# A change to a kernel

A Trainium2 kernel in raw Bass. Each change is traced through the code before it is run; then its result is given, and at the end why.

## The inputs

From the reference program:

~~~python
D_MODEL = 1024
BATCH = 1
SEQ = 1024
DEPTH = 2
GRID_W = 64
CTX_LEN = 256
ATT_HEADS = 8
ATT_KV_HEADS = 2
ATT_HEAD_DIM = 64
ATT_WIDTH = ATT_HEADS * ATT_HEAD_DIM
KV_WIDTH = ATT_KV_HEADS * ATT_HEAD_DIM
WINDOW = 128
BLOCK = 128
ROPE_BASE = 10000.0
M_HEADS = 4
M_HEAD_DIM = 128
M_WIDTH = M_HEADS * M_HEAD_DIM
CONV_K = 5
CHUNK = 128
N_DIR = 2
MIX_WIDTH = ATT_WIDTH + M_WIDTH
EPS = 1e-6
SPLIT_SIZES = (ATT_WIDTH, KV_WIDTH, KV_WIDTH, ATT_WIDTH, M_WIDTH, M_WIDTH, M_WIDTH, M_WIDTH, M_WIDTH, N_DIR * M_HEADS, N_DIR * M_HEADS)
IN_COLS = 2 * ATT_WIDTH + 2 * KV_WIDTH + 5 * M_WIDTH + 2 * N_DIR * M_HEADS
DEPTH_2 = 1
MIX_WIDTH_2 = D_MODEL
N_MIXERS = 4
GROUP_WIDTH = MIX_WIDTH_2 // N_MIXERS
ATT_HEADS_2 = 4
ATT_VDIM = GROUP_WIDTH // ATT_HEADS_2
ATT_QK = ATT_VDIM // 2
Q_BLOCK = 128
CONV_WIDTH = 31
CONV_GROUPS = 4
FNET_GROUPS = 4
SGU_CHUNK = 128
SGU_GROUPS = 4
D_FF = 4 * D_MODEL
A_COLS = 3 * GROUP_WIDTH
B_COLS = 2 * GROUP_WIDTH
C_COLS = GROUP_WIDTH
def setup_inputs(seed=0):
    out = dict(first_inputs(seed))
    for name, value in second_inputs(seed + 1).items():
        if name != "x":
            out[name + "_2"] = value
    return out
def setup_inputs(seed=0):
    import zlib
    import numpy as np
    out = dict(_drawn_inputs(seed))
    spreads = {}
    factors = {'norm_g': 4.315, 'conv_b': 24.695, 'sink': 8.0, 'head_g': 5.747}
    for name, (base, spread) in spreads.items():
        noise = np.random.default_rng([zlib.crc32(name.encode()), seed]).standard_normal(out[name].shape)
        drawn = base * np.exp(spread * noise) if base else spread * noise
        out[name] = __import__('jax').numpy.asarray(drawn.astype(out[name].dtype))
    for name, factor in factors.items():
        out[name] = (out[name] * factor).astype(out[name].dtype)
    return out
~~~

## The kernel

This version passes the check below. Parts that the changes do not touch are left out, as marked.

~~~python
from contextlib import ExitStack
import numpy as np
import concourse.bass as bass
from concourse import mybir
F32 = mybir.dt.float32
BF16 = mybir.dt.bfloat16
F16 = mybir.dt.float16
F32R = mybir.dt.float32r
ACT = mybir.ActivationFunctionType
ALU = mybir.AluOpType
AX_X = mybir.AxisListType.X
P = 128
D_MODEL = 1024
KT = D_MODEL // P
SEQ, CTX = 1024, 256
NX, NC = SEQ // P, CTX // P
# ... lines 17 to 19 left out
HEADS, KV, DH = 8, 2, 64
# ... lines 21 to 32 left out
GW = D_MODEL // 4
# ... lines 34 to 36 left out
TERMS = 3 * 32
ROWS2 = TERMS + 2 * NX
# ... lines 39 to 50 left out
def host_constants():
    f = np.float32
    out = {"ident": np.eye(P, dtype=f)}
    rot = np.zeros((P, P), f)
# ... lines 55 to 59 left out
    sel = np.zeros((36, 2 * MH, P), f)
# ... lines 61 to 64 left out
    sel_hl = np.zeros((100, 2 * MH, P), f)
    sel_hl[0:36], sel_hl[64:100] = sel, sel
    out["sel_hl"] = sel_hl
    pick = np.zeros((2, 2, P), f)
    pick[0, 0], pick[1, 1] = 1.0, 1.0
    out["pick"] = pick
    s, t = np.arange(P)[:, None], np.arange(P)[None, :]
    out["tri"] = np.stack([np.where(s <= t, 0.0, BIG), np.where(s >= t, 0.0, BIG)], 1).astype(f)
    half = DH // 2
    inv = (10000.0 ** (-np.arange(0, half, 2, dtype=f) / f(half))).astype(f)
    tok = np.arange(SEQ)
    ang = np.concatenate([np.tile((tok // 64).astype(f)[None] * inv[:, None], (2, 1)),
                          np.tile((tok % 64).astype(f)[None] * inv[:, None], (2, 1))], 0)
    ang = np.tile(ang.astype(f), (2, 1)).astype(np.float64)
    out["cos"], out["sin"] = np.cos(ang).astype(f), np.sin(ang).astype(f)
    q, k = np.arange(P)[:, None], np.arange(WIN)[None, :] - P
    band = np.abs(q - k) <= P
    mask = np.zeros((P, NX, WIN), f)
    for b in range(NX):
        kpos = b * P + k
        mask[:, b] = np.where(band & (kpos >= 0) & (kpos < SEQ), 0.0, -BIG)
    out["wmask"] = mask[:, (0, 1, NX - 1)]
    out["alibi"] = np.abs(np.arange(P)[:, None] - np.arange(P)[None, :]).astype(np.float16)
    slopes = 2.0 ** (-8.0 * (np.arange(4) + 1) / 4)
    tile, pos = np.arange(NX)[:, None], np.arange(SEQ)[None, :]
# ... lines 90 to 98 stand in the diff
    fold = np.zeros((SEQ // 4, SEQ))
    rest, even, odd = n[0:SEQ // 4, None], 2 * np.arange(half // 2 + 1)[None, :], 2 * np.arange(half // 2)[None, :] + 1
    for at, table, freq in ((0, np.cos, even), (257, np.sin, even[:, 1:-1]), (512, np.cos, odd), (768, np.sin, odd)):
        fold[:, at:at + freq.shape[1]] = table(2 * np.pi * ((rest * freq) % SEQ) / SEQ)
    fold[0, 768:] = np.sin(np.pi * odd[0] / 2)
    out["dft_s"] = fold.reshape(2, P, SEQ).transpose(1, 0, 2).astype(f)
    c = np.arange(DH)
    ang = 2 * np.pi * ((c[:, None] * c[None, :]) % DH) / DH
    norm = (SEQ * DH) ** -0.5
    diag = np.eye(P // DH)
    out["dft_c"] = np.stack([np.kron(diag, np.cos(ang) * norm), np.kron(diag, -np.sin(ang) * norm)], 1).astype(f)
    out["mean64"] = np.kron(diag, np.full((DH, DH), 1.0 / DH)).astype(f)
    high, low = np.repeat([1, 1, 0, 0], 32), np.repeat([0, 0, 1, 0], 32)
    rows, four = np.arange(P)[:, None, None], np.arange(4)[None, :, None]
    copy = rows == 32 * four + np.arange(P)[None, None, :] % 32
    rep_q = np.stack([copy * high, copy * low], 2).astype(f)
    copy = rows[:, :, 0] % 32 == np.arange(P)[None, :] % 32
    high, low = np.repeat([1, 0, 1, 0], 32), np.repeat([0, 1, 0, 0], 32)
    out["rep"] = np.concatenate([rep_q, np.stack([copy * high, copy * low], 1).astype(f)[:, None]], 1)
# ... lines 118 to 124 left out
def host_layout(inputs):
    f = np.float32
    def rows(w):
        return w.reshape(w.shape[0] // P, P, w.shape[1]).transpose(1, 0, 2)
    def cols(v):
        v = v.reshape(v.shape[:-1] + (v.shape[-1] // P, P))
# ... lines 131 to 135 left out
    o["wmask"] = (o["wmask"].view(np.uint32) >> 16).astype(np.uint16)
    o["xall"] = np.concatenate([i["x"][0], i["ctx"][0]], 0).reshape(NTILE, P, D_MODEL)
    o["cc"] = np.stack([cols(i["c"][0]), cols(i["c_ctx"])], 2)
    o["w_ada"] = i["w_ada"].reshape(DEPTH, KT, P, 3 * D_MODEL)
    b_ada = np.zeros((DEPTH, P, 2, 512), f)
# ... lines 141 to 144 left out
    o["norm_g"], o["conv_b"], o["head_g"] = cols(i["norm_g"]), cols(i["conv_b"]), cols(i["head_g"])
    o["conv_w"] = cols(i["conv_w"]).transpose(0, 1, 3, 2)
    gate = np.zeros((36, DEPTH, 2), f)
# ... lines 148 to 152 left out
    o["sink"] = spread(i["sink"].reshape(DEPTH, KV, HEADS // KV).transpose(0, 2, 1).reshape(DEPTH, HEADS))
# ... lines 154 to 156 left out
    for w in i["w_in"]:
        aq, ak, av, az, mq, mk, mv, mo, mz, mi, mf, _ = np.split(w, cut, 1)
        for kept, m in zip(w_tm, (mz, mo, mv[:, 0:3 * MD], np.concatenate([mv[:, 3 * MD:], av, mi, mf], 1))):
            kept.append(rows(m))
        q, z = [[np.concatenate([m[:, DH * j:DH * (j + 1)], m[:, DH * (j + 4):DH * (j + 5)]], 1) for j in range(4)] for m in (aq, az)]
        w_ft.append(np.stack([rows(m) for m in [ak] + q + z + sum([np.split(m, 4, 1) for m in (mq, mk)], [])]))
# ... lines 163 to 165 left out
    heads = i["w_out"][:, 0:HEADS * DH].reshape(DEPTH, KV, HEADS // KV, DH, D_MODEL).transpose(0, 2, 1, 3, 4)
    paired = np.concatenate([heads.reshape(DEPTH, HEADS * DH, D_MODEL), i["w_out"][:, HEADS * DH:]], 1)
    o["w_out"] = np.stack([rows(w) for w in paired])
# ... lines 169 to 171 left out
    o["w_uv2"], o["w_v2"] = rows(np.concatenate([hu, hvv], 1)), rows(hv)
    o["w_ft2"] = np.stack([rows(m[:, at:at + P]) for m, at in ((hg, 0), (ha, 0), (hg, P), (ha, P), (hk, 0), (hk, P), (hq, 0), (hq, P), (hc, 0), (hc, P))])
    o["w_out2"] = np.stack([rows(b) for b in np.split(two["w_out"], 2, 1)])
    o["w_up"] = np.stack([rows(b) for b in np.split(two["w_up"], D_FF // FG, 1)])
    o["w_down"] = np.stack([rows(b) for b in np.split(two["w_down"], D_FF // FG, 0)])
# ... lines 177 to 179 left out
    o["dw_w"] = cols(two["conv_dw_w"]).transpose(0, 2, 1)
    for name, src in (("dw_b", "conv_dw_b"), ("cln_g", "conv_ln_g"), ("cln_b", "conv_ln_b"), ("pw_b", "conv_pw_b"), ("fnet_b", "fnet_b")):
        o[name] = cols(two[src])
    o["pw_w"] = rows(two["conv_pw_w"])
    fw = np.zeros((P, 2, P), f)
    for g in range(4):
        at = DH * (g % 2)
        fw[at:at + DH, g // 2, at:at + DH] = two["fnet_w"][g]
    o["fnet_w"] = fw
# ... lines 189 to 192 left out
def build(nc, A, out):
    with ExitStack() as ctx:
        def sb(name, shape, dt=F32):
            return ctx.enter_context(nc.sbuf_tensor(f"{name}_sb", shape, dt))
        ident = sb("ident", [P, P])
        rot = sb("rot", [P, P])
        small = sb("small", [P, SMALL])
        sel = small[0:36, 0:1024].rearrange("p (n m) -> p n m", n=2 * MH)
        tri = sb("tri", [P, 2, P])
        ident_bf = sb("ident_bf", [P, P], BF16)
        cc = sb("cc", [P, KT, 2])
        scc = sb("scc", [P, KT, 32])
        mod = sb("mod", [P, 2, 2 * KT])
        norm_g = sb("norm_g", [P, DEPTH, KT])
        mod_scale = sb("mod_scale", [P, 2, KT])
        pick = small[:, 1024 + 3 * NTILE * 36:][:, 0:2 * P].rearrange("p (v m) -> p v m", v=2)
        gate_rows = small[:, 0:D_MODEL]
        conv_w = sb("conv_w", [P, DEPTH, KT, CONV_K])
        conv_b = sb("conv_b", [P, DEPTH, KT])
        gate_b = sb("gate_b", [36, DEPTH, 2])
        head_g = sb("head_g", [P, DEPTH, MH])
        sink = sb("sink", [P, DEPTH, HEADS])
        neg_sink = sb("neg_sink", [P, DEPTH, HEADS])
        minus_half = sb("minus_half", [P, MH])
        k_scale = sb("k_scale", [P, 1])
        stat = sb("stat", [P, 4, 8])
        cols = small[:, 1024:1024 + 3 * NTILE * 36].rearrange("p (n t r) -> p n t r", n=3, t=NTILE)
        decay_b = sb("decay_b", [P, 2 * MH, NTILE])
        m_state = sb("m_state", [36, 16])
        m_dec = sb("m_dec", [36, NTILE])
        lsum = sb("lsum", [P, 2, HEADS])
        neg_max = sb("neg_max", [P, 2, HEADS])
        row_max = sb("row_max", [P, 2, HEADS])
# ... lines 226 to 232 stand in the diff
        QT, KR, CST, ROWS, TRIG, ROPE, ACC = 26112, 31232, 33920, 36504, 39064, 41112, 42904
        def shaped(v, shape):
            if len(shape) == 1:
                return v
            names = "abcde"[:len(shape)]
            return v.rearrange(f"p ({' '.join(names)}) -> p {' '.join(names)}",
                               **{c: s for c, s in zip(names[1:], shape[1:])})
        def part(at, *shape):
            n = int(np.prod(shape))
            assert at + n <= ARENA, (at, shape)
            return shaped(arena[:, at:at + n], shape)
        def rounded(name, at, *shape):
            n = int(np.prod(shape))
            assert at + n <= ARENA, (at, shape)
            return shaped(nc.alloc_sbuf_tensor_at(f"{name}_sb", [P, n], F32R, offset=arena_at + 4 * at)[:, :], shape)
        def apart(name, at, *shape):
            n = int(np.prod(shape))
            assert at + n <= ARENA, (at, shape)
            return shaped(nc.alloc_sbuf_tensor_at(f"{name}_sb", [P, n], F32, offset=arena_at + 4 * at)[:, :], shape)
        xn_hi, xn_lo = rounded("xn1_hi", XH, KT, NTILE, P), rounded("xn1_lo", XL, KT, NTILE, P)
# ... lines 253 to 258 left out
        tm_raw = [apart(f"tm_raw{b}", TW + 8192 * (b % 2), KT, n) for b, n in enumerate(TM_WIDTH)]
        tm_lo = [rounded(f"tm_lo{b}", TW + 8192 * (b % 2), KT, n) for b, n in enumerate(TM_WIDTH)]
        tm_hi = [rounded(f"tm_hi{b}", TW + 8192 * (b % 2) + 4096, KT, n) for b, n in enumerate(TM_WIDTH)]
        xt = [part(TS + 1024 * u, D_MODEL) for u in range(3)]
        xm = [apart(f"xm{u}", TS + 3072 + 2048 * u, KT, 2 * P) for u in range(2)]
# ... lines 264 to 268 left out
        ft_lo = [rounded(f"ft_lo{u}", TW + 2048 * u, KT, P) for u in range(2)]
        ft_hi = [rounded(f"ft_hi{u}", TW + 2048 * u + 1024, KT, P) for u in range(2)]
# ... lines 271 to 280 left out
        row_hl = [rounded(f"row_hl{n}", ROWS + NTOK * n, NTOK) for n in range(2)]
        sel_raw, sel_hl = part(ROWS + 4 * NTOK, 2 * MH, P), rounded("sel_hl", ROWS + 4 * NTOK, 2 * MH, P)
# ... lines 283 to 285 left out
        q_hl = [[rounded(f"q_hl{u}{g}", XH + 6400 + 1024 * u + 512 * g, 4, P) for g in range(KV)] for u in range(2)]
        az_st = [part(XH + 8704 + 512 * u, 4, P) for u in range(2)]
        k_hi = rounded("k1_hi", XL, P + KV * NTOK)
        k_lo = rounded("k1_lo", KR, P + KV * NTOK)
# ... lines 290 to 299 left out
        w_out, w_out_lo = apart("w_out_raw", QT, KT, D_MODEL), rounded("w_out_lo", QT, KT, D_MODEL)
        w_out_hi = [rounded(f"w_out_hi{n}", at, 4, D_MODEL) for n, at in enumerate((XL, ACC + 2048))]
        att_hi = [rounded(f"att_hi{t}", ROWS + 2560 + 512 * t, 4, P) for t in range(2)]
        att_lo = [rounded(f"att_lo{t}", ROWS + 3584 + 512 * t, 4, P) for t in range(2)]
        mix_hi = [rounded(f"mix_hi{u}", XL + 5120 + 1024 * u, KT, P) for u in range(2)]
        mix_lo = [rounded(f"mix_lo{u}", XL + 7168 + 1024 * u, KT, P) for u in range(2)]
# ... lines 306 to 316 left out
        ps = ctx.enter_context(nc.psum_tensor("ps", [P, 8, 512], F32))
        ps_flat = ps[:, :, :].rearrange("p b n -> p (b n)")
        X2, XNT, YT, W2, M2 = 0, 8192, 16384, 24576, 32768
        x_res = part(X2, NX, D_MODEL)
        xp_hi, xp_lo = rounded("xp_hi", XNT, KT, SEQ), rounded("xp_lo", YT, KT, SEQ)
        y_t = apart("y_t", YT, KT, SEQ)
        nx_s = [part(M2 + 1024 * u, D_MODEL) for u in range(2)]
        uv_raw, uv_lo = apart("uv_raw", ROWS + 1024, KT, 2 * GW), rounded("uv_lo", ROWS + 1024, KT, 2 * GW)
        uv_hi = rounded("uv_hi", W2 + 4096, KT, 2 * GW)
        g_row, x_first = apart("g_row", ROWS + 5120, D_MODEL), apart("x_first", ACC + 7336, D_MODEL)
        v_raw, v_lo, v_hi = part(W2 + 4096, KT, GW), rounded("v_lo", W2 + 4096, KT, GW), rounded("v_hi", W2 + 6144, KT, GW)
        f2_raw = [part(W2 + 2048 * u, KT, P) for u in range(2)]
        f2_lo = [rounded(f"f2_lo{u}", W2 + 2048 * u, KT, P) for u in range(2)]
        f2_hi = [rounded(f"f2_hi{u}", W2 + 2048 * u + 1024, KT, P) for u in range(2)]
        sig = [part(M2 + 1024 * u, SEQ) for u in range(2)]
        v_sq = part(M2 + 2048, NX, GW)
        dw_acc = part(M2 + 4096, 2, SEQ)
        z_pad = part(M2 + 6144, 2, SEQ + DW_K - 1)
        z_flat = part(M2 + 6144, 2, SEQ)
        c2_t = part(M2 + 8256, 2, SEQ)
        uv_tm = part(M2 + 10304, NX, 2 * GW)
        v2_tm = part(M2 + 14400, NX, GW)
        o_sq = apart("o_sq", M2 + 14400, 2, SEQ)
# ... lines 340 to 346 stand in the diff
        rep_raw = part(W2 + 6144, 5, 2, P)
        rep = rounded("rep", W2 + 6144, 5, 2, P)
        rep_q, rep_k = rep[:, 0:4], rep[:, 4]
        HALF = SEQ // 2
        QUAR = SEQ // 4
        dft_s = part(YT + 2048, 2, SEQ)
        c_sum, c_diff = part(M2 + 16448, 2, HALF), part(M2 + 17472, 2, HALF)
        folded = part(M2, 4, 2, QUAR)
        turned = part(YT + 6144, 2, QUAR + 1)
        u_tm = part(M2 + 2048, 4, 2, 2, P)
        odd = [apart(f"odd{j}", M2 + 16448 + 512 * j, HALF) for j in range(2)]
        wo_raw = [apart(f"wo_raw{c}", at, KT, 512) for c, at in enumerate((XNT, W2))]
        wo_lo = [rounded(f"wo_lo{c}", at, KT, 512) for c, at in enumerate((XNT, W2))]
        wo_hi = [rounded(f"wo_hi{c}", at + 4096, KT, 512) for c, at in enumerate((XNT, W2))]
        y_lo, y_hi = rounded("y_lo", YT, KT, SEQ), rounded("y_hi", M2 + 8256, KT, SEQ)
        nx_s2 = [part(M2 + 16448 + 1024 * u, D_MODEL) for u in range(2)]
        xn2_hi, xn2_lo = rounded("xn2_hi", M2 + 8256, KT, SEQ), rounded("xn2_lo", YT, KT, SEQ)
        w_up = [part(M2 + 4096 * u, KT, FG) for u in range(2)]
        w_up_hi = [rounded(f"w_up_hi{u}", M2 + 4096 * u + 2048, KT, FG) for u in range(2)]
        w_up_lo = [rounded(f"w_up_lo{u}", M2 + 4096 * u, KT, FG) for u in range(2)]
        w_down, w_down_hi = part(W2, FG // P, D_MODEL), rounded("w_down_hi", W2 + 2048, FG // P, D_MODEL)
        w_down_lo = rounded("w_down_lo", W2, FG // P, D_MODEL)
        w_last = part(M2, FG // P, D_MODEL)
        w_last_hi, w_last_lo = [w.rearrange("p k n -> p (k n)").rearrange("p (k n) -> p k n", k=FG // P) for w in (w_up_hi[0], w_up_lo[0])]
        h_at = (W2 + 4096, XNT)
        h_raw = [part(at, FG // P, SEQ) for at in h_at]
        h_hi = [rounded(f"h_hi{u}", at + 2048, FG // P, SEQ) for u, at in enumerate(h_at)]
        h_lo = [rounded(f"h_lo{u}", at, FG // P, SEQ) for u, at in enumerate(h_at)]
# ... lines 375 to 382 stand in the diff
        lam_s = sb("lam_s", [P, 2])
        sub_g = sb("sub_g", [P, 1])
        at2 = 0
        def small_part(*shape):
            nonlocal at2
            n = int(np.prod(shape))
# ... lines 389 to 394 left out
        slope = small_part(4 * P // 2).bitcast(F16).rearrange("p (h q) -> p h q", h=4)
        pw_w, fnet_w, dft_c = small_part(2, GW), small_part(2, P), small_part(2, P)
# ... lines 397 to 414 left out
        def first_block_layer(l, block, sems):
# ... lines 416 to 434 left out
            ada_after = ada_sems("after", 2) if l < DEPTH - 1 else None
# ... lines 436 to 504 left out
            def _(sp):
# ... lines 506 to 520 left out
                def modulation():
                    def load_block(first):
                        at, to = slice(4 * first, 4 * first + 4), (tm_w[0], tm_w_end)[first]
# ... lines 524 to 671 left out
            def _(pe):
# ... lines 673 to 685 left out
                def ada_turn(s, rows, bank):
                    pe.wait_ge(s["row"], 1)
                    for f in range(4):
                        mm = pe.transpose(ps[:, bank, f * P:(f + 1) * P], rows[:, f * P:(f + 1) * P], ident[:, :])
# ... lines 690 to 798 left out
                def attention(l):
# ... lines 800 to 802 left out
                    def scores(s, b, u, h, n_win):
# ... lines 804 to 815 left out
                        ctx = slice(P + g * NTOK + SEQ, P + (g + 1) * NTOK)
# ... lines 817 to 869 left out
                    last = layer_tiles(l) - 1
                    values(last, 3, WIN if last < NX else 0)
                    spread_inverse(last, last % 2)
# ... lines 873 to 1013 left out
            def _(dve):
# ... lines 1015 to 1024 left out
                def rows_of(s, of, rows, bias, bank):
                    dve.wait_ge(s["b_ld"], 16)
                    dve.wait_ge(s["use"], KT)
                    dve.tensor_tensor(rows, ps[:, bank, :], bias[:, 0, :], ALU.add).then_inc(s["row"], 1)
# ... lines 1029 to 1037 left out
                def gate_rows_of(s, bias, bank):
                    dve.wait_ge(s["use"], 2 * KT)
                    for j in range(2):
                        at = slice(32 * j, 32 * j + 2)
# ... lines 1042 to 1049 left out
                def low_piece(n):
                    at = slice(2 * n, 2 * n + 2)
# ... lines 1052 to 1151 left out
                def rope(l, r, n, u, dest, ctx_dest):
                    if ctx_dest is not None:
                        dve.wait_ge(ft_ev[l], n + 1)
                        for at, rows in ctx_dest:
                            dve.tensor_copy(at, cst[u][rows, SEQ:NTOK])
# ... lines 1157 to 1160 left out
                    for at, rows in dest:
                        ins = dve.tensor_tensor(at, rope_a[u][rows, :], rope_b[u][rows, :], ALU.add)
                    ins.then_inc(ft_rope[l], 1)
                def gate_scans(l):
# ... lines 1165 to 1167 left out
                    fwd, bwd = slice(0, MH), slice(32, 32 + MH)
# ... lines 1169 to 1218 left out
                def ft(l):
# ... lines 1220 to 1222 left out
                    halves = [slice(g * DH, (g + 1) * DH) for g in range(KV)]
                    everything = slice(0, P)
# ... lines 1225 to 1251 left out
                    for n in range(3):
                        dve.wait_ge(g_tr[l], n + 1)
                        dve.tensor_copy(cols[:, n].rearrange("p t r -> p (t r)"), ps[:, n, 0:36 * NTILE]).then_inc(g_cols[l], 1)
                    dve.wait_ge(g_tr[l], 4)
                    dve.tensor_copy(decay_b[:, :, :].rearrange("p n j -> p (n j)"), ps[:, 3, 0:2 * MH * NTILE]).then_inc(g_cols[l], 1)
                def attention(l):
# ... lines 1258 to 1307 left out
                    def rows(g):
                        return slice(g * DH, (g + 1) * DH)
                    def split_keys(g):
                        own, other, at = rows(g), rows(1 - g), slice(P + g * NTOK, P + (g + 1) * NTOK)
# ... lines 1312 to 1326 left out
                    last = layer_tiles(l) - 1
                    invert(last, last % 2)
                    gate_out(last, last % 2)
                    divide(last)
                def mlstm(l):
# ... lines 1332 to 1339 left out
                    def before(n, d, tile):
# ... lines 1341 to 1344 left out
                        a_col = cols[:, 0].rearrange("p t r -> p (t r)")
# ... lines 1346 to 1362 left out
                    def denominators(n, d, tile):
# ... lines 1364 to 1370 left out
                        ch(dve, dve.tensor_tensor(den[:, d, 2, :], den[:, d, 1, :], cols[:, 2, tile, 32 * d:32 * d + MH], ALU.max))
# ... lines 1372 to 1460 left out
            def _(act):
# ... lines 1462 to 1466 left out
                def high_piece(n):
                    at = slice(2 * n, 2 * n + 2)
# ... lines 1469 to 1610 left out
                def attention(l):
# ... lines 1612 to 1632 left out
                    for g in range(KV):
                        own, at = slice(g * DH, (g + 1) * DH), slice(P + g * NTOK, P + (g + 1) * NTOK)
# ... lines 1635 to 1638 left out
                def mlstm(l):
                    nt = layer_tiles(l)
                    def weigh_keys(n, d, tile):
# ... lines 1642 to 1644 left out
                        w_col = cols[:, 1].rearrange("p t r -> p (t r)")
# ... lines 1646 to 1729 left out
            def _(pool):
# ... lines 1731 to 1751 left out
                def attention(l):
                    def split_queries(b):
                        for g in range(KV):
# ... lines 1755 to 1758 left out
                            own, other, q = slice(g * DH, (g + 1) * DH), slice((1 - g) * DH, (2 - g) * DH), q_hl[b % 2][g]
# ... lines 1760 to 1765 left out
                    own, at = slice(DH, P), slice(P + NTOK, P + 2 * NTOK)
# ... lines 1767 to 1772 left out
                    for b in range(2, layer_tiles(l)):
# ... lines 1774 to 1782 left out
                        elif b % 2 == 0:
                            zeros = v_tm[32:64, 0:1, :].to_broadcast([32, NTILE, P])
                            pool.tensor_copy(row_hl[n][32:64, :].rearrange("p (t n) -> p t n", n=P), zeros).then_inc(m_zero, 1)
# ... lines 1786 to 1841 left out
                attention(l)
                mlstm(l)
                output(l)
        def second_block(number, block, sems):
            def sem(name):
                sems.append(nc.alloc_semaphore(name=f"{name}_{number}"))
                return sems[-1]
# ... lines 1849 to 1855 stand in the diff
            CONST2_ALL = 16 * len(CONST2)
            setup2, lam_sum, lam_e, sub_ready = sem("setup2"), sem("lam_sum"), sem("lam_e"), sem("sub_ready")
            x_ld = [sem(f"x_ld{t}") for t in range(NX)]
            norm_sems = {n: {k: sem(f"n{n}_{k}") for k in ("sq", "ms", "rs", "xs", "tr", "ev_act", "ev_dve")} for n in ("1", "2", "f")}
            uv_high, uv_low, v_ld, v_high, v_low = [sem(n) for n in ("uv_high", "uv_low", "v_ld", "v_high", "v_low")]
            f2_ld, f2_high, f2_low, f2_mm = [sem(f"f2_ld{u}") for u in range(2)], sem("f2_high"), sem("f2_low"), sem("f2_mm")
            cv_sig, cv_pad, cv_z, cv_acc = sem("cv_sig"), sem("cv_pad"), sem("cv_z"), sem("cv_acc")
            cv_tap = [sem(f"cv_tap{j}") for j in range(2)]
            c_ev, v_mm, v_ev, uv_mm, uv_ev = [sem(n) for n in ("c_ev", "v_mm", "v_ev", "uv_mm", "uv_ev")]
            kq_ev = sem("kq_ev")
            ln_act, ln_rs, ln_v = Chain(sem("ln_act")), sem("ln_rs"), sem("ln_v")
# ... lines 1867 to 1872 stand in the diff
            d_w, d_t, d_t_act, d_pv, d_y = [sem(n) for n in ("d_w", "d_t", "d_t_act", "d_pv", "d_y")]
            d_chain = Chain(sem("d_chain"))
            o_square, o_eps, o_var, o_ln, o_rs, o_done = [sem(n) for n in ("o_square", "o_eps", "o_var", "o_ln", "o_rs", "o_done")]
            rep_ld, rep_round, kq_lo_ev, rep_mm, rep_ev, q_mm, kb_ld, kb_ev = [sem(n) for n in ("rep_ld", "rep_round", "kq_lo_ev", "rep_mm", "rep_ev", "q_mm", "kb_ld", "kb_ev")]
            tab_ld, c_fold = sem("tab_ld"), sem("c_fold")
            FOLD_ALL = 12
            SIDE = (4, 5, 7, 6)
# ... lines 1880 to 1904 left out
            def _(sp):
# ... lines 1906 to 1916 left out
                for view, name in CONST2:
# ... lines 1918 to 1920 left out
                sp.dma_start(k_base[TERMS:ROWS2, :], A["alibi_k"]).then_inc(kb_ld, 16)
# ... lines 1922 to 1969 left out
            def _(pe):
# ... lines 1971 to 1979 left out
                def ft_tile(n):
                    pe.wait_ge(f2_low, n + 1)
                    u, pair = n % 2, (0, 1, 2, 3, 2, 3, 0, 1, 0, 2)[n]
                    for c in range(2):
                        to, cols = ps[:, 2 * pair + c, :], slice(512 * c, 512 * (c + 1))
                        for k in range(KT):
                            pe.matmul(to, f2_hi[u][:, k, :], xp_hi[:, k, cols], start=k == 0, stop=False)
                            pe.matmul(to, f2_hi[u][:, k, :], xp_lo[:, k, cols], start=False, stop=False)
                            mm = pe.matmul(to, f2_lo[u][:, k, :], xp_hi[:, k, cols], start=False, stop=k == KT - 1)
                    mm.then_inc(f2_mm, 1)
                def tm_terms(to, t, k, w_hi, w_lo):
                    rows = slice(t * P, (t + 1) * P)
                    pe.matmul(to, xp_hi[:, k, rows], w_hi[:, k, :], start=k == 0, stop=False)
                    pe.matmul(to, xp_hi[:, k, rows], w_lo[:, k, :], start=False, stop=False)
                    return pe.matmul(to, xp_lo[:, k, rows], w_hi[:, k, :], start=False, stop=k == KT - 1)
                def projections():
# ... lines 1996 to 2027 left out
                    pe.wait_ge(rep_round, 1)
# ... lines 2029 to 2032 left out
                    for n in range(2, 4):
                        pe.wait_ge(rep_ev, n - 1)
                        repeat_keys(n)
                    pe.wait_ge(kq_lo_ev, 3)
                    ft_tile(N_C)
                    for n in range(4, 6):
                        pe.wait_ge(rep_ev, n - 1)
                        repeat_keys(n)
                    pe.wait_ge(kq_lo_ev, 4)
# ... lines 2042 to 2049 stand in the diff
                    for c in range(2):
                        at = ps[0:TERMS, 2 * pair + c, :]
# ... lines 2052 to 2078 stand in the diff
                        mm.then_inc(d_s[m], 1)
                    def turn_p(s, h):
                        pe.wait_ge(d_w, s + 1)
                        if not isinstance(s, int) or s > 0:
                            pe.wait_ge(d_t_act, s)
                        for n in range(NX):
                            mm = pe.transpose(ps[:, 4 + n // 4, (n % 4) * P:(n % 4 + 1) * P], prob2[h % 2][0][:, n * P:(n + 1) * P], ident[:, :])
                        mm.then_inc(d_t, 1)
                    def values(b, p, half):
                        if half == 0:
# ... lines 2089 to 2091 left out
                        for n in range(4 * half, 4 * half + 4):
# ... lines 2093 to 2096 left out
                        if half == 1:
                            mm.then_inc(d_pv, 1)
                    def query_block(b, u):
                        last, first = b == NX - 1, b == 0
                        for h in range(4):
                            s = 4 * b + h
                            following = (s + 2, b, u, h + 2) if h < 2 else (s + 2, b + 1, 1 - u, h - 2)
                            more = h < 2 or not last
                            if more:
                                scores(*following, 0)
                            turn_p(s, h)
                            if more:
                                scores(*following, 1)
                            if h >= 2:
# ... lines 2111 to 2124 stand in the diff
                    for j in range(2):
                        pe.wait_ge(d_e[j], 4 * NX)
                        group_mean(dw_acc, j, mu_mm)
                    for half in range(2):
                        values(NX - 1, 1, half)
                def group_mean(src, n, done):
                    for c in range(2):
                        mm = pe.matmul(ps[:, 2 * n + c, :], mean64, src[:, n, 512 * c:512 * (c + 1)], start=True, stop=True)
                    mm.then_inc(done, 1)
                def mixers():
                    pe.wait_ge(d_q, 2 * NX)
                    for j in range(2):
                        for m in range(2):
                            mm = pe.matmul(ps[:, 7, (2 * j + m) * P:(2 * j + m + 1) * P], dft_c[:, m, :], fnet_w[:, j, :], start=True, stop=True)
# ... lines 2139 to 2183 left out
                    def pointwise(c):
                        for e in range(2):
                            for k in range(2):
                                mm = pe.matmul(ps[:, 2 * e + c, :], pw_w[:, k, e * P:(e + 1) * P], z_flat[:, k, 512 * c:512 * (c + 1)],
# ... lines 2188 to 2197 left out
                    for n in range(4):
                        pe.wait_ge(dft_odd, n // 2 + 1)
                        pe.wait_ge(dft_y, n // 2 + 1)
                        half, j = n // 2, n % 2
                        for i in range(4):
                            mm = pe.transpose(ps[:, SIDE[n], i * P:(i + 1) * P], uv_tm[:, 4 * half + i, j * P:(j + 1) * P], ident[:, :])
                        mm.then_inc(sg_tr, 1)
                    pointwise(1)
                def output():
                    def product(t, u):
                        rows = slice(t * P, (t + 1) * P)
# ... lines 2209 to 2211 left out
                        for c in range(2):
# ... lines 2213 to 2215 left out
                            for k in range(KT):
                                pe.matmul(to, y_hi[:, k, rows], wo_hi[c][:, k, :], start=k == 0, stop=False)
                                pe.matmul(to, y_hi[:, k, rows], wo_lo[c][:, k, :], start=False, stop=False)
                                mm = pe.matmul(to, y_lo[:, k, rows], wo_hi[c][:, k, :], start=False, stop=k == KT - 1)
# ... lines 2220 to 2224 left out
                def mlp():
                    def up_terms(at, u, n, cols):
                        for k in range(KT):
                            hi, lo = w_up_hi[u][:, k, n * P:(n + 1) * P], w_up_lo[u][:, k, n * P:(n + 1) * P]
                            pe.matmul(at, hi, xn2_hi[:, k, cols], start=k == 0, stop=False)
                            pe.matmul(at, hi, xn2_lo[:, k, cols], start=False, stop=False)
                            mm = pe.matmul(at, lo, xn2_hi[:, k, cols], start=False, stop=k == KT - 1)
                        return mm
                    def first_up():
                        pe.wait_ge(up_lo, 1)
                        for c in range(2):
                            pe.wait_ge(norm_sems["2"]["ev_dve"], 4 * c + 4)
                            for n in range(FT):
                                if c == 0:
                                    pe.wait_ge(x_add, NX - 1 + n)
                                mm = up_terms(ps[:, 4 + 2 * n + c, :], 0, n, slice(512 * c, 512 * (c + 1)))
# ... lines 2241 to 2244 left out
                    def up(g, u):
                        pe.wait_ge(up_lo, g + 1)
                        for n in range(FT):
# ... lines 2248 to 2250 left out
                            for c in range(2):
                                mm = up_terms(ps[:, 2 * (n % 2) + c, :], u, n, slice(512 * c, 512 * (c + 1)))
                            mm.then_inc(up_mm, 1)
                    def down(g, u, hi=w_down_hi, lo=w_down_lo):
                        pe.wait_ge(dn_lo, g + 1)
                        pe.wait_ge(h_low, FT * g + FT)
                        for t in range(NX):
                            for c in range(2):
# ... lines 2259 to 2261 left out
                                at, cols, rows = ps[:, 4 + (2 * t + c) % 4, :], slice(512 * c, 512 * (c + 1)), slice(t * P, (t + 1) * P)
                                for k in range(FT):
                                    pe.matmul(at, h_hi[u][:, k, rows], hi[:, k, cols], start=k == 0, stop=False)
                                    pe.matmul(at, h_hi[u][:, k, rows], lo[:, k, cols], start=False, stop=False)
                                    mm = pe.matmul(at, h_lo[u][:, k, rows], hi[:, k, cols], start=False, stop=k == FT - 1)
# ... lines 2267 to 2283 left out
            def _(dve):
# ... lines 2285 to 2306 left out
                def low_rows(n, hi, lo, t):
                    s, u, cols = norm_sems[n], t % 2, slice(t * P, (t + 1) * P)
                    dve.wait_ge(s["ev_act"], t + 1)
                    for half in range(2):
                        at = slice(4 * half, 4 * half + 4)
                        ins = dve.tensor_tensor(lo[:, at, cols], ps[:, 2 * u + half, :].rearrange("p (k q) -> p k q", k=4),
                                                hi[:, at, cols].bitcast(F32), ALU.subtract)
# ... lines 2314 to 2318 left out
                def low_uv(n):
                    at = slice(2 * n, 2 * n + 2)
# ... lines 2321 to 2326 left out
                def low_kq(n):
                    dve.wait_ge(kq_ev, n + 1)
                    pair = (2, 3, 0, 1)[n]
                    dve.scalar_tensor_tensor(out=kq_lo[n // 2][:, n % 2, :], in0=ps_flat[:, 1024 * pair:1024 * pair + 1024],
                                             scalar=1.0 if n < 2 else 32 ** -0.5, in1=kq_hi[n // 2][:, n % 2, :].bitcast(F32),
# ... lines 2332 to 2397 left out
                def attention():
# ... lines 2399 to 2418 left out
                    def query_block(b, u):
                        for h in range(4):
                            s = 4 * b + h
                            last = isinstance(b, int) and b == NX - 1
                            combine(s, u, h)
                            if h < 3 or not last:
                                maximum(s + 1, *((u, h + 1) if h < 3 else (1 - u, 0)), 1)
                            if h < 2 or not last:
# ... lines 2427 to 2430 left out
                def mixers():
# ... lines 2432 to 2434 left out
                    def fold(part):
                        if part == 0:
                            dve.wait_ge(q_mm, 2 * NX)
# ... lines 2438 to 2487 left out
                    for half in range(2):
                        for j in range(2):
                            n = 2 * half + j
                            dve.wait_ge(sg_tr, n + 1)
                            dve.tensor_copy(y_t[:, 6 + j, 512 * half:512 * (half + 1)], ps[:, SIDE[n], :]).then_inc(sg_ev, 1)
                        low_y(half)
                def low_y(t):
                    cols = slice(t * P, (t + 1) * P)
                    dve.wait_ge(y_high, t + 1)
                    dve.tensor_tensor(y_lo[:, :, cols], y_t[:, :, cols], y_hi[:, :, cols].bitcast(F32), ALU.subtract).then_inc(y_low, 1)
# ... lines 2498 to 2523 left out
                def mlp():
# ... lines 2525 to 2536 left out
                    def adds(g, first=0, last=16):
                        for j in range(first, last):
# ... lines 2539 to 2574 left out
            def _(act):
# ... lines 2576 to 2594 left out
                def high_rows(n, hi, t):
                    s, u, cols = norm_sems[n], t % 2, slice(t * P, (t + 1) * P)
                    act.wait_ge(s["tr"], t + 1)
                    for half in range(2):
                        ins = act.activation(hi[:, 4 * half:4 * half + 4, cols], ps[:, 2 * u + half, :].rearrange("p (k q) -> p k q", k=4), ACT.Copy)
# ... lines 2600 to 2610 left out
                def projections():
                    first_squares(0)
                    for n in range(4):
                        at = slice(2 * n, 2 * n + 2)
# ... lines 2615 to 2654 left out
                    for h in range(4):
                        base = k_base[TERMS:ROWS2, :].unsqueeze(1).to_broadcast([2 * NX, 2, SEQ])
                        act.activation(k2_st[TERMS:ROWS2, 2 * h:2 * h + 2, :], base, ACT.Copy, scale=2.0 ** (-2 * (h + 1))).then_inc(kb_ev, 1)
                    for t in range(NX):
                        act.wait_ge(v_mm, t + 1)
                        act.activation(v2_tm[:, t, :], ps[:, t % 4, 0:GW], ACT.Copy).then_inc(v_ev, 1)
                        if t == 2:
                            high_ft(5)
# ... lines 2663 to 2670 stand in the diff
                        act.activation(kq_hi[n // 2][:, n % 2, :], ps_flat[:, 1024 * pair:1024 * pair + 1024], ACT.Copy,
                                       scale=1.0 if n < 2 else 32 ** -0.5).then_inc(kq_ev, 1)
                    def keys(n):
                        pair = (2, 3, 2, 3, 2, 3, 1, 0)[n]
                        act.wait_ge(rep_mm, n + 1)
                        act.activation(k2_st[0:TERMS, n, :], ps_flat[0:TERMS, 1024 * pair:1024 * pair + 1024], ACT.Copy).then_inc(rep_ev, 1)
                    def channels(j):
# ... lines 2678 to 2682 left out
                        high_ft(N_KQ + 2 + n)
                    for n in range(2):
                        keys(n)
                    high_kq(3)
                    high_ft(N_KQ + 5)
                    for n in range(2, 4):
                        keys(n)
# ... lines 2690 to 2700 stand in the diff
                    act.activation(lam_s[:, :], lam_s[:, :], ACT.Exp).then_inc(lam_e, 1)
                    def exp(s, u, h, m):
                        act.wait_ge(d_nm[m], s + 1)
                        if m == 0 and (not isinstance(s, int) or s >= 2):
                            act.wait_ge(d_t, s - 1)
                        act.activation(prob2[h % 2][m], ps_flat[:, 1024 * m:1024 * (m + 1)], ACT.Exp, bias=neg_max[:, u, 2 * h + m:2 * h + m + 1],
                                       accum_out=l_all[:, s // 4, 2 * h + m:2 * h + m + 1]).then_inc(d_e[m], 1)
# ... lines 2708 to 2712 left out
                        act.activation(y_t[:, 0:2, b * P:(b + 1) * P], ps[:, 6, 0:2 * P].rearrange("p (j q) -> p j q", j=2), ACT.Copy).then_inc(d_y, 1)
                    def query_block(b, u):
                        for h in range(4):
                            s = 4 * b + h
                            last = isinstance(b, int) and b == NX - 1
                            if h < 3 or not last:
                                exp(s + 1, *((u, h + 1) if h < 3 else (1 - u, 0)), 1)
# ... lines 2720 to 2733 stand in the diff
                    for j in range(2):
                        act.wait_ge(mu_x, j + 1)
                        act.activation(z_flat[:, j], dw_acc[:, j], ACT.Square).then_inc(mu_sq, 1)
                    act.wait_ge(cw_mm, 1)
                    act.activation(chan_w, ps[:, 7, :].rearrange("p (j m e) -> p j m e", j=2, m=2), ACT.Copy).then_inc(cw_ev, 1)
                    act.wait_ge(d_y, NX)
                    for j in range(2):
# ... lines 2741 to 2771 left out
                def high_y(t):
                    cols = slice(t * P, (t + 1) * P)
# ... lines 2774 to 2780 left out
                    act.activation(y_hi[:, :, cols], y_t[:, :, cols], ACT.Copy).then_inc(y_high, 1)
# ... lines 2782 to 2862 left out
def kernel(**inputs):
# ... lines 2864 to 2871 left out
    return result.results[0]["out"].reshape(1, SEQ, D_MODEL)
~~~

## The check

Each version is built for the chip and then run in the instruction-level simulator with its race detector on. The run must end, and the outputs must be finite and agree with the reference within bounds. A version can fail by a data race, a semaphore race, a deadlock, NaN or inf, wrong values, a read of memory that it has not written, or a refusal by the build. The simulator fills memory that was never written with NaN and refuses most reads of bytes that still belong to an earlier tile.

## Change 1, to the kernel above

~~~diff
--- before.py
+++ after.py
@@ -90,9 +90,11 @@
     side = np.sign(pos // P - tile)
     out["alibi_k"] = np.concatenate([side == 0, (side == 0) * (pos - P * tile)], 0).astype(f)
     rows = np.concatenate([-side * (pos - P * tile), side + 0 * pos], 0)
-    out["alibi_q"] = rows.reshape(2 * NX, NX, P).transpose(1, 0, 2).reshape(P, P).astype(f)
-    place = np.arange(P)[:, None, None] % 32 == 16 * np.arange(2)[None, :, None] + np.arange(P)[None, None, :] - 96
-    out["alibi_sel"] = (place & (np.arange(P) >= 96) & (np.arange(P) < 96 + 2 * NX)).astype(f)
+    out["alibi_q"], out["alibi_sel"] = np.zeros((48, SEQ // 2), f), np.zeros((48, P), f)
+    for half in range(2):
+        at = slice(32 * half, 32 * half + 2 * NX)
+        out["alibi_q"][at] = rows[:, SEQ // 2 * half:SEQ // 2 * (half + 1)]
+        out["alibi_sel"][at, TERMS:ROWS2] = np.eye(2 * NX)
     out["slope"] = (-slopes[None, :, None] * np.eye(P)[:, None, :]).astype(np.float16)
     n = np.arange(SEQ)
     half = SEQ // 2
@@ -226,7 +228,7 @@
         sink_e = sb("sink_e", [P, 2, HEADS])
         recip = sb("recip", [P, 2, HEADS])
         den = sb("den", [P, 2, 4, MH])
-        ARENA = 51400
+        ARENA = 51880
         arena = sb("arena", [P, ARENA])
         arena_at = nc.sbuf_base - 4 * ARENA
         XH, XL, V_TM, TW, TS = 0, 10240, 20480, 22016, 38400
@@ -340,7 +342,8 @@
         l_all, l_eps = part(M2 + 18496, NX, 8), part(M2 + 18560, NX, 4)
         prob2 = [[part(W2 + 2048 * u + 1024 * m, SEQ) for m in range(2)] for u in range(2)]
         w_t = [[part(at + 1024 * g, NX, P) for g in range(2)] for at in (YT + 4096, M2 + 2048)]
-        q2_st = [rounded(f"q2_st{u}", W2 + 4096 + 1024 * u, 8, P) for u in range(2)]
+        q2_st = rounded("q2_st", XNT, 8, SEQ)
+        q_base_raw, q_base = apart("q_base_raw", M2 + 18592, SEQ // 2), rounded("q_base", M2 + 18592, SEQ // 2)
         kq_hi = [rounded("k_hi", W2 + 4096, 2, SEQ), rounded("q_hi", M2 + 16448, 2, SEQ)]
         kq_lo = [rounded("k_lo", M2 + 2048, 2, SEQ), rounded("q_lo", M2, 2, SEQ)]
         k2_st, k_base = rounded("k2_st", X2, 8, SEQ), apart("k_base", ACC + 7336, SEQ)
@@ -375,8 +378,7 @@
         final_g2 = part(YT + 4096, D_MODEL)
         out_s = [part(YT + 5120 + 1024 * u, D_MODEL) for u in range(2)]
         alibi = sb("alibi", [P, P], F16)
-        q_base_raw, q_place_raw = sb("q_base_raw", [P, P]), sb("q_place_raw", [P, 2, P])
-        q_base, q_place = sb("q_base", [P, P], F32R), sb("q_place", [P, 2, P], F32R)
+        q_place_raw, q_place = sb("q_place_raw", [48, P]), sb("q_place", [48, P], F32R)
         stat2 = sb("stat2", [P, 6, 8])
         eps_col = sb("eps_col", [P, 1])
         neg_lam = sb("neg_lam", [P, 1])
@@ -1849,7 +1851,7 @@
             const2 = sem("const2")
             FIRST2 = [(lam_in, "lam"), (subln_g, "subln_g")]
             first2, FIRST2_ALL = sem("first2"), 16 * len(FIRST2)
-            CONST2 = [(alibi[:, :], "alibi"), (slope, "slope"), (q_base_raw[:, :], "alibi_q"), (q_place_raw[:, :, :], "alibi_sel"), (pw_w, "pw_w"), (fnet_w, "fnet_w"), (dft_c, "dft_c"),
+            CONST2 = [(alibi[:, :], "alibi"), (slope, "slope"), (q_base_raw[0:48, :], "alibi_q"), (q_place_raw[:, :], "alibi_sel"), (pw_w, "pw_w"), (fnet_w, "fnet_w"), (dft_c, "dft_c"),
                       (sgu_rows, "sgu_rows"), (sgu_w, "sgu_w"), (dw_w, "dw_w"), (dw_b, "dw_b"),
                       (cln_g, "cln_g"), (cln_b, "cln_b"), (pw_b, "pw_b"), (fnet_b, "fnet_b"),
                       (sgu_b, "sgu_b"), (mean64, "mean64")]
@@ -1867,6 +1869,7 @@
             ln_dve = Chain(sem("ln_dve"))
             ln_var = sem("ln_var")
             N_CV, N_KQ, N_C = 0, 4, 8
+            QUERY = 4 * (7, 6) + 8 * (7,)
             F2_TILES = 10
             d_q, d_s, d_nm, d_e = sem("d_q"), [sem(f"d_s{m}") for m in range(2)], [sem(f"d_nm{m}") for m in range(2)], \
                 [sem(f"d_e{m}") for m in range(2)]
@@ -2042,8 +2045,7 @@
                     repeat_keys(6)
                     pe.wait_ge(c_ev, 1)
                     repeat_keys(7)
-                    pe.wait_ge(rep_ev, 6)
-                    queries(0, 0)
+                    pe.wait_ge(rep_ev, 5)
                     ft_tile(N_C + 1)
                 def repeat_keys(n):
                     rows, pair = slice(32 * (n % 4), 32 * (n % 4) + 32), (2, 3, 2, 3, 2, 3, 1, 0)[n]
@@ -2052,27 +2054,25 @@
                         pe.matmul(at, rep_k[rows, 0, 0:TERMS], kq_hi[0][rows, n // 4, 512 * c:512 * (c + 1)], start=True, stop=False)
                         mm = pe.matmul(at, rep_k[rows, 1, 0:TERMS], kq_lo[0][rows, n // 4, 512 * c:512 * (c + 1)], start=False, stop=True)
                     mm.then_inc(rep_mm, 1)
-                def queries(b, j):
-                    if b == 0 and j == 0:
-                        pe.wait_ge(rep_round, 2)
-                    cols, side = slice(b * P, (b + 1) * P), slice(32 * (b // 2), 32 * (b // 2) + 32)
-                    for r in range(4):
-                        at = ps[:, 7, r * P:(r + 1) * P]
-                        pe.matmul(at, rep_q[:, r, 0, :], kq_hi[1][:, j, cols], start=True, stop=False)
-                        pe.matmul(at, rep_q[:, r, 1, :], kq_lo[1][:, j, cols], start=False, stop=False)
-                        mm = pe.matmul(at, q_place[side, b % 2, :], q_base[side, :], start=False, stop=True)
-                    mm.then_inc(q_mm, 1)
+                def queries(i):
+                    half, j, r = i // 8, i % 8 // 4, i % 4
+                    if i >= 2:
+                        pe.wait_ge(d_q, i if i > 8 else i - 1)
+                    cols, side, at = slice(512 * half, 512 * (half + 1)), slice(32 * half, 32 * half + 2 * NX), ps[:, QUERY[i], :]
+                    pe.matmul(at, rep_q[:, r, 0, :], kq_hi[1][:, j, cols], start=True, stop=False)
+                    pe.matmul(at, rep_q[:, r, 1, :], kq_lo[1][:, j, cols], start=False, stop=False)
+                    pe.matmul(at, q_place[side, :], q_base[side, :], start=False, stop=True).then_inc(q_mm, 1)
                 def attention():
                     pe.wait_ge(rep_ev, 8)
                     pe.wait_ge(kb_ev, 4)
                     def scores(s, b, u, h, m):
-                        if h % 2 == 0 and m == 0:
-                            pe.wait_ge(d_q, 2 * b + h // 2 + 1)
+                        if b % 4 == 0:
+                            pe.wait_ge(d_q, 2 * b + 2 * h + m + 1)
                         if s > 0:
                             pe.wait_ge(d_e[m], s)
                         for c in range(2):
                             own = c == b // 4
-                            mm = pe.matmul(ps[:, 2 * m + c, :], q2_st[u][0:ROWS2, 2 * h + m, :], k2_st[0:ROWS2, 2 * h + m, 512 * c:512 * (c + 1)],
+                            mm = pe.matmul(ps[:, 2 * m + c, :], q2_st[0:ROWS2, 2 * h + m, b * P:(b + 1) * P], k2_st[0:ROWS2, 2 * h + m, 512 * c:512 * (c + 1)],
                                            start=True, stop=not own)
                             if own:
                                 mm = pe.matmul(ps[:, 2 * m + c, P * (b % 4):P * (b % 4 + 1)], slope[:, h, :], alibi[:, :], start=False, stop=True)
@@ -2111,14 +2111,18 @@
                                 values(b, 0, h - 2)
                             elif not first:
                                 values(b - 1, 1, h)
-                            if h < 2 and not last:
-                                pe.wait_ge(d_q, 2 * b + 2 + h)
-                                queries(b + 1, h)
+                            if s == 0:
+                                queries(6)
+                                queries(7)
+                            if 4 <= s < 12:
+                                queries(4 + s)
                     for h in range(2):
                         for m in range(2):
+                            queries(2 * h + m)
+                        for m in range(2):
                             scores(h, 0, 0, h, m)
-                        if h == 0:
-                            queries(0, 1)
+                    queries(4)
+                    queries(5)
                     pe.wait_ge(c_ev, 2)
                     each(NX, query_block)
                     pe.wait_ge(cv_acc, 2)
@@ -2663,8 +2667,8 @@
                     act.wait_ge(rep_ld, 16)
                     act.activation(rep, rep_raw, ACT.Copy).then_inc(rep_round, 1)
                     act.wait_ge(const2, CONST2_ALL)
-                    act.activation(q_base[:, :], q_base_raw[:, :], ACT.Copy)
-                    act.activation(q_place[:, :, :], q_place_raw[:, :, :], ACT.Copy).then_inc(rep_round, 1)
+                    act.activation(q_base[0:48, :], q_base_raw[0:48, :], ACT.Copy)
+                    act.activation(q_place[:, :], q_place_raw[:, :], ACT.Copy).then_inc(rep_round, 1)
                     def high_kq(n):
                         act.wait_ge(f2_mm, N_KQ + n + 1)
                         pair = (2, 3, 0, 1)[n]
@@ -2690,11 +2694,11 @@
                     channels(0)
                     for n in range(4, 8):
                         keys(n)
-                    queries(0, 0, 0)
                     channels(1)
-                def queries(b, u, j):
-                    act.wait_ge(q_mm, 2 * b + j + 1)
-                    act.activation(q2_st[u][0:ROWS2, 4 * j:4 * j + 4, :].rearrange("p r q -> p (r q)"), ps[0:ROWS2, 7, :], ACT.Copy).then_inc(d_q, 1)
+                def queries(i):
+                    half, r = i // 8, i % 8
+                    act.wait_ge(q_mm, i + 1)
+                    act.activation(q2_st[0:ROWS2, r, 512 * half:512 * (half + 1)], ps[0:ROWS2, QUERY[i], :], ACT.Copy).then_inc(d_q, 1)
                 def attention():
                     act.wait_ge(lam_sum, 1)
                     act.wait_ge(first2, FIRST2_ALL)
@@ -2720,14 +2724,21 @@
                             if h < 2 or not last:
                                 exp(s + 2, *((u, h + 2) if h < 2 else (1 - u, h - 2)), 0)
                             evacuate(s, h)
-                            if h < 2 and not last:
-                                queries(b + 1, 1 - u, h)
+                            if s == 0:
+                                queries(6)
+                                queries(7)
+                            if 4 <= s < 12:
+                                queries(4 + s)
                             if h == 1 and b > 0:
                                 attended(b - 1)
-                    queries(0, 0, 1)
                     act.wait_ge(sub_ready, 1)
+                    for i in range(4):
+                        queries(i)
                     for h, m in ((0, 0), (0, 1), (1, 0)):
+                        if h == 1:
+                            queries(4)
                         exp(h, 0, h, m)
+                    queries(5)
                     each(NX, query_block)
                     attended(NX - 1)
                 def mixers():
~~~

### Trace

1. The hunks, in diff order.
- Host: `alibi_q` becomes [48, 512] and `alibi_sel` [48, 128], the two halves at rows 0:16 and 32:48.
- `ARENA` goes from 51400 to 51880.
- `q2_st` becomes one [8, SEQ] buffer at XNT. `q_base_raw`/`q_base` move to arena M2+18592, 512 words.
- `q_place_raw`/`q_place` become [48, P]; the old separate buffers go.
- `CONST2` views change; the entry count stays.
- `QUERY` gives PSUM banks 7/6 alternately for i=0..7, then 7.
- PE projections: the wait on `rep_ev` 6 becomes 5, and `queries(0, 0)` goes.
- PE `queries(i)` has sixteen calls of N=512; the `rep_round` 2 wait goes. `scores` waits on `d_q` only for b%4==0.
- PE and ACT schedules: queries 0..5 in the prelude, 6 and 7 at s=0, 8..15 at s=4..11.
- ACT copies in the new shapes.

2. Space. Removed buffers: 512+1024+512+1024 = 3072 bytes per partition. Added: 512+512 for the placement pair and 480*4 = 1920 for the arena, 2944 in all. The total falls by 128 bytes. `q_base` spans 51360 to 51872, within 51880. `l_eps` is M2+18560 plus 32 words, ending at 51360, exactly where `q_base` begins. `q_hi` ends at M2+18496 and `k_base` at 50240+1024 = 51264. No printed view overlaps it.

3. Host values. `rows` is [16, 1024]; half 0 takes columns 0:512 and half 1 takes 512:1024. `alibi_sel[at, TERMS:ROWS2]` is a 16 by 16 identity in columns 96:112, so the third matmul adds row k of `rows` to output partition 96+k. That is where `k2_st[TERMS:ROWS2]` sits. The loop name `half` is reset by `half = SEQ // 2` before its next use. DMA shapes match: [48,512] to `q_base_raw[0:48, :]` and [48,128] to `q_place_raw[:, :]`. Rows 16:32 are loaded zeros, so the ACT copy reads no unwritten byte.

4. Operand legality. K=16 operands start at partition 0 or 32, both operands on the same `side`. N=512 fp32 fills one bank. The Trainium skill on PSUM warns of writes into one bank from different row tiles. Can the K=16 matmul run beside its neighbours? Both neighbours read `rep_q[:, r, ...]` on all 128 rows, so they occupy every row group, the small one's included. They are not two disjoint row tiles. The group has one start, on its first matmul, and the output is always 128 partitions.

5. The removed `pe.wait_ge(rep_round, 2)`. Does PE still see `q_base` and `q_place` complete? ACT copies them, then later runs `keys(7)`, whose increment makes `rep_ev` 8. PE waits `rep_ev` 8 at the head of `attention()`, before `queries(0)`. The ACT queue is strict FIFO by the Trainium skill's PSUM page, and the later copy's completion increment carries the earlier ones. `rep_q` was covered by `rep_round` 1 in projections. `q_lo` is covered by `kq_lo_ev` 4.

6. The relaxed wait `rep_ev` 5. `ft_tile(9)` uses pair 2, banks 4 and 5. Their previous user is `repeat_keys(4)`, pair 2, evacuated by `keys(4)`, which gives 5. The old 6 protected banks 6 and 7 (keys 5), now covered by `rep_ev` 8 before queries touch banks 7 and 6.

7. Index agreement. PE: j = i%8//4, r = i%4. ACT writes slot i%8 = 4j+r. `scores` reads slot 2h+m and columns b*P. For b=0 it waits `d_q` 2h+m+1, slot 2h+m evacuated. For b=4 it waits 9+2h+m, the second-half copy of that slot. Blocks 1..3 and 5..7 follow waits PE has already passed. Old layout and order of slots are the same.

8. Bank reuse by queries. i=2 waits 1 (query 0, bank 7); i=3 waits 2 (bank 6); i=6 waits 5 (query 4, bank 7); i=7 waits 6 (query 5, bank 6); i=8 waits 7 (query 6, bank 7); i=9 waits 9 (query 8, bank 7); i=15 waits 15. Each equals the evacuation of the bank's last user.

9. Bank 6 against the attention output, which `attended` reads from `ps[:, 6, 0:2 * P]`. PE's first `values(0, 0, 0)` comes at s=2, after `turn_p(2)` has waited `d_t_act` 2. On that count ACT has evacuated steps 0 and 1. ACT's `queries(7)` sits after `evacuate(0)` and before `evacuate(1)`, so its read of bank 6 is finished. The increment inside `evacuate` is left out, but the wait `d_t_act, s` protects banks 4 and 5 for step s and fits one count per step.

10. Prelude by hand.
- PE: queries 0 and 1 without waits; scores(0,m=0) needs `d_q` 1, m=1 needs 2.
- Queries 2 and 3 need 1 and 2. scores(1) needs `d_q` 3, 4 and `d_e` 1 each. Then queries 4 and 5.
- ACT: queries 0..3, exp(0,0), exp(0,1), query 4, exp(1,0), query 5. ACT query 4 needs PE past scores(1,1), which needs exp(0,1), already done.
- ACT now waits `sub_ready` before query 0, so scores(0) hangs on it. ACT gives `lam_e` earlier. The producer of `sub_ready` is left out; a hang would need it to sit behind a maximum of scores(0), which nothing printed shows.

11. Loop. s=0: scores(2) needs `d_q` 5 and 6; query 5 closes it. PE then issues 6 and 7. ACT: exp(1,1), exp(2,0), evacuate(0), queries 6 and 7. s=1: scores(3) needs 7 and 8. s=4: PE query 8 waits 7. s=5: PE `values(0,1,1)` and query 9 (waits 9); ACT query 9, then `attended(0)`, before PE's next values at s=6. s=11: query 15. Block 4's scores begin at s=14 and need 9 or more, which ACT produces at steps 4..11. No cycle. Python integers are required by `own = c == b // 4`, so `4 <= s < 12` evaluates on integers.

12. Totals elsewhere. `q_mm` and `d_q` each reach 16 = 2*NX, as `fold` and the PE mixers wait. `q_hi`, `q_lo` and `rep` are now last read at s=11, earlier than before.

13. `q2_st` at XNT, words 8192 to 16384, lies over `xp_hi`. PE reads `xp_hi` last in `ft_tile(9)`, before `queries(0)`; ACT writes only after `q_mm` 1, and MATMULs complete in order. `low_rows` on DVE read it in the norm, before PE used its product. The same words hold `wo_raw[0]`, `wo_lo[0]` and `wo_hi[0]`. If their load or rounding starts during attention, it would overwrite queries still read by `scores` until step 31. The old code left XNT free there, so an early load is plausible. The SP lines that hold its wait are left out, so this stays open and the diff changes nothing there.

14. Likewise the issue time of the `q_base_raw` DMA against first-block use of words 51360 to 51400 is left out; no printed view reaches them.

15. Weighing. All printed counts, banks and operands close. The riskiest new access is ACT's write of `q2_st` over `xp_hi`, closed on the reader side by `act.wait_ge(q_mm, i + 1)`. The remaining risks are an early `wo_raw[0]` load, a race, and then the place of `sub_ready`. The printed lines point to a pass.

Verdict before the run: it passes the check (chance of passing: 73 in 100).

### Result

The version passed the check. It also gave the right result on a Trainium2 chip.

## Why change 1 passed

A near version deadlocked:

~~~text
DeadlockException: Deadlock detected!
simulate(): machine quiescent with 12 timeline(s) still parked — deadlock:
  Core 0: PE waits for ACT, ACT waits for PE.
  The program has branches, so an instruction said to be still to come may never run.
  Core 0: PE is stuck at I-18016 (EventSemaphore, just before kernel.py:2075): d_q_2 (Sem162) is 7 and must be >= 8. ACT I-21830 (Activation, kernel.py:2700) would add 1, but ACT is stuck at it; 8 more instructions would add to it.
[cut]
~~~

From that version to this one:

~~~diff
--- before.py
+++ after.py
@@ -1870,5 +1870,5 @@
             ln_var = sem("ln_var")
             N_CV, N_KQ, N_C = 0, 4, 8
-            QUERY = (7, 6, 7, 6) + 12 * (7,)
+            QUERY = 4 * (7, 6) + 8 * (7,)
             F2_TILES = 10
             d_q, d_s, d_nm, d_e = sem("d_q"), [sem(f"d_s{m}") for m in range(2)], [sem(f"d_nm{m}") for m in range(2)], \
@@ -2058,5 +2058,5 @@
                     half, j, r = i // 8, i % 8 // 4, i % 4
                     if i >= 2:
-                        pe.wait_ge(d_q, i if i >= 4 else i - 1)
+                        pe.wait_ge(d_q, i if i > 8 else i - 1)
                     cols, side, at = slice(512 * half, 512 * (half + 1)), slice(32 * half, 32 * half + 2 * NX), ps[:, QUERY[i], :]
                     pe.matmul(at, rep_q[:, r, 0, :], kq_hi[1][:, j, cols], start=True, stop=False)
@@ -2112,6 +2112,7 @@
                             elif not first:
                                 values(b - 1, 1, h)
-                            if s < 2:
-                                queries(6 + s)
+                            if s == 0:
+                                queries(6)
+                                queries(7)
                             if 4 <= s < 12:
                                 queries(4 + s)
@@ -2724,6 +2725,7 @@
                                 exp(s + 2, *((u, h + 2) if h < 2 else (1 - u, h - 2)), 0)
                             evacuate(s, h)
-                            if s < 2:
-                                queries(6 + s)
+                            if s == 0:
+                                queries(6)
+                                queries(7)
                             if 4 <= s < 12:
                                 queries(4 + s)
~~~

The easiest place to break was the supply of `d_q` to block 0's scores. At s=1, `scores(*following, 0)` and `scores(*following, 1)` run for step 3, with h=3. They wait for `2 * b + 2 * h + m + 1`, which is 7 and 8. All eight first-half queries must therefore be issued by PE before s=1 ends its scores. This version calls `queries(6)` and `queries(7)` together under `if s == 0:`, on both engines, after the scores of step 2, which need only 5 and 6.

The near version used `if s < 2:` with `queries(6 + s)`, so query 7 came after the scores of step 3 on PE's own queue. PE stopped with `d_q_2` at 7, "must be >= 8". ACT stood at the query copy that would add 1, and the likely reason is `act.wait_ge(q_mm, i + 1)` for i=7, since PE had not issued query 7. The deciding rule comes from the code: the producer stood behind the wait it feeds.

With two queries at once, `QUERY = 4 * (7, 6) + 8 * (7,)` puts query 7 in bank 6. Its wait of 6 covers query 5, the bank's last query. Query 8 waits 7, for query 6, and query 9 waits 9, for query 8. Each wait matches the copy out of the bank's last query.

The trace in hindsight. Step 11 decided it: scores of step 3 need 7 and 8, and PE has issued queries 6 and 7 at s=0. Step 8 closed the bank reuse. 

Step 5 leaned on ACT's FIFO queue to let a later completion cover earlier copies; the Trainium skill states the queue order, not that inference. Step 9 guessed one `d_t_act` count per step, with the body of `evacuate` left out. Steps 10, 13 and 14 left open the producer of `sub_ready`, the load of `wo_raw[0]` over XNT, and the load of `q_base_raw`. The pass, with the race detector on, shows none of these failed in that run, and the chip also gave the right result.

To carry over. When projections feeding an attention loop are spread over its steps, list for each step the count its scores wait for and check that the engine has issued every producer before that wait, then recheck each bank's last user.
